# A change to a kernel

A Trainium2 kernel in raw Bass. Each change is traced through the code before it is run; then its result is given, and at the end why.

## The inputs

From the reference program:

~~~python
D_MODEL = 1024
BATCH = 1
SEQ = 128
DEPTH = 2
DEC_BATCH = 1
DEC_SEQ = 512
PAST_LEN = 128
GRID_W = 64
EPS = 1e-6
ROPE_BASE = 10000.0
Q_BLOCK = 128
N_BRANCH = 4
BRANCH_W = D_MODEL // 4
NA_HEADS = 4
NA_HEAD_DIM = 64
NA_KH = 8
NA_KW = 16
MLA_HEADS = 4
MLA_NOPE = 64
MLA_ROPE = 32
MLA_V = 64
MLA_Q_RANK = 384
MLA_KV_RANK = 256
DF_HEADS = 4
DF_HD = 32
DF_V = 64
SSM_HEADS = 4
SSM_P = 64
SSM_GROUPS = 2
SSM_N = 64
SSM_CONV = 3
SSM_CHUNK = 128
SSM_CONV_DIM = SSM_HEADS * SSM_P + 2 * SSM_GROUPS * SSM_N
N_EXPERTS = 16
EXPERT_FF = 1024
CAP_FACTOR = 2
IN_WIDTHS = (NA_HEADS * NA_HEAD_DIM, NA_HEADS * NA_HEAD_DIM, NA_HEADS * NA_HEAD_DIM,
             MLA_Q_RANK, MLA_KV_RANK, MLA_ROPE,
             DF_HEADS * 2 * DF_HD, DF_HEADS * 2 * DF_HD, DF_HEADS * DF_V,
             SSM_HEADS * SSM_P, SSM_HEADS * SSM_P, SSM_GROUPS * SSM_N, SSM_GROUPS * SSM_N, 2 * SSM_HEADS,
             N_BRANCH * D_MODEL)
IN_WIDTH = sum(IN_WIDTHS)
~~~

The reference program's inputs, by name, type and shape:

~~~text
x_prompt: float32 [1, 128, 1024]
x_sample: float32 [1, 512, 1024]
cache_na_k: float32 [1, 2, 128, 4, 64]
cache_na_v: float32 [1, 2, 128, 4, 64]
cache_mla_ckv: float32 [1, 2, 128, 256]
cache_mla_krope: float32 [1, 2, 128, 32]
cache_df_k: float32 [1, 2, 128, 4, 2, 32]
cache_df_v: float32 [1, 2, 128, 4, 64]
state_ssm: float32 [1, 2, 2, 4, 64, 64]
c: float32 [1, 1024]
c_ctx: float32 [1024]
mod_w: float32 [2, 1024, 6144]
mod_b: float32 [2, 6144]
norm1_g: float32 [2, 1024]
norm2_g: float32 [2, 1024]
w_in: float32 [2, 1024, 7080]
na_rel_bias: float32 [2, 4, 15, 31]
mla_q_norm_g: float32 [2, 384]
mla_kv_norm_g: float32 [2, 256]
mla_w_uq: float32 [2, 384, 384]
mla_w_ukv: float32 [2, 256, 512]
df_lambda: float32 [2, 4, 32]
df_subln_g: float32 [2, 64]
ssm_conv_w: float32 [2, 3, 512]
ssm_conv_b: float32 [2, 512]
ssm_dt_bias: float32 [2, 2, 4]
ssm_a_log: float32 [2, 2, 4]
ssm_d: float32 [2, 4]
ssm_norm_g: float32 [2, 256]
w_branch: float32 [2, 4, 256, 1024]
w_out: float32 [2, 1024, 1024]
router_w: float32 [2, 1024, 16]
exp_w_gate: float32 [2, 16, 1024, 1024]
exp_w_up: float32 [2, 16, 1024, 1024]
exp_w_down: float32 [2, 16, 1024, 1024]
final_norm_g: float32 [1024]
~~~

## The kernel

This version passes the check below. Parts that the changes do not touch are left out, as marked.

~~~python
import math
from contextlib import ExitStack, contextmanager
import numpy as np
import concourse.bass as bass
from concourse import mybir
F32 = mybir.dt.float32
F32R = mybir.dt.float32r
ALU = mybir.AluOpType
ACT = mybir.ActivationFunctionType
AXX = mybir.AxisListType.X
P = 128
D = 1024
KD = D // P
SAMPLE, PROMPT, CTX = 512, 128, 128
T = SAMPLE + PROMPT
NT = T // P
KEYS = SAMPLE + CTX + PROMPT
OWN_P = SAMPLE + CTX
DEPTH = 2
GRID_W = 64
ROWS = SAMPLE // GRID_W
EPS = 1e-6
HEADS = 4
NE = 16
FF = 1024
CAP_S, CAP_P = 2 * SAMPLE // NE, 2 * PROMPT // NE
SLOTS = CAP_S + CAP_P
QR, KVR, ROPE = 384, 256, 32
# ... lines 29 to 34 left out
GROUPS = ((0, 0, SAMPLE), (1, SAMPLE, T))
class Count:
    def __init__(self, sem):
        self.sem, self.n = sem, 0
# ... lines 39 to 42 left out
    def link(self, eng, ins):
        self.mark(ins)
        eng.wait_ge(self.sem, self.n)
class Load:
    def __init__(self, sem):
        self.sem, self.n = sem, 0
# ... lines 49 to 58 left out
        def sem(name):
            s = own.enter_context(nc.semaphore(name))
            sems.append(s.num)
            return s
        def sb(name, shape, dt=F32):
            return own.enter_context(nc.sbuf_tensor(name, shape, dt))
        block = ExitStack()
# ... lines 66 to 69 left out
def layer_row(ap, layer):
    names = " ".join(f"d{i}" for i in range(len(ap.shape) - 1))
    first, rest = ("d0", names.split(" ", 1)[1] if " " in names else "")
    return ap[bass.ds(layer, 1)].rearrange(f"l {names} -> (l {first}) {rest}".strip())
def chunk_columns(vec):
    return vec.rearrange("(c p) -> p c", p=P)
C_ID, C_LE, C_GE, C_ROT, C_BLK, C_ONE, C_SLOT, C_WIN = 0, 128, 256, 384, 512, 640, 768, 768 + SLOTS
# ... lines 77 to 94 left out
def build(nc, io):
    with ExitStack() as whole:
        def sb(name, shape, dt=F32):
            return whole.enter_context(nc.sbuf_tensor(name, shape, dt))
        g = {}
        g["ps"] = whole.enter_context(nc.psum_tensor("ps", [P, 8, 512], F32))
        g["cst"] = sb("cst", [P, C_END])
# ... lines 102 to 108 left out
        g["fin"] = sb("fin", [P, KD])
# ... lines 110 to 113 left out
        def tensor(scope, name, shape, dt=F32, side=None):
            g[name] = scope.enter_context(nc.sbuf_tensor(name, shape, dt, side=side))
        begin(nc, io, g)
        with nc.Fori(0, DEPTH) as layer:
            modulation(nc, io, g, layer)
            with ExitStack() as heads, ExitStack() as branches:
# ... lines 120 to 125 left out
                with ExitStack() as attn:
# ... lines 127 to 129 left out
                    tensor(attn, "cq", [P, 3, T])
# ... lines 131 to 137 stand in the diff
                tensor(branches, "merge_raw", MERGE_RAW, side="right")
# ... lines 139 to 143 left out
                tensor(moe, "expert_raw", EXPERT_RAW)
# ... lines 145 to 154 left out
IN_RAW, MERGE_RAW, EXPERT_RAW = [P, 2, KD, 2 * P + 4], [P, 2, KD + 2, 2 * P], [P, 4, KD, 512]
FEATURE_UNITS = FEATURE_CHUNKS // 2
# ... lines 157 to 162 left out
GATE_UNITS, OUT_UNITS = 4 * KD // 2, KD // 2
def merge_loads(i):
    return 32 if i < GATE_UNITS else 16
def load_merge(sp, io, g, layer, i):
# ... lines 167 to 173 left out
    else:
# ... lines 175 to 187 stand in the diff
        @block.sync
        def _(sp):
            start_loads.start(sp, g["cst"][:], io["cst"])
            start_loads.start(sp, g["x"][:], io["x"])
            start_loads.start(sp, g["cond"][:], io["cond"])
            start_loads.start(sp, g["fin"][:], io["fin"])
            sp.wait_ge(start_loads.sem, start_loads.total)
def modulation(nc, io, g, layer):
    ps, vec, mod, cst = g["ps"], g["vec"], g["mod"], g["cst"]
    NCH, RAW, SPLIT, KH = 12, 4, 4, KD // 2
    with stage(nc) as (block, sem, sb):
# ... lines 199 to 211 left out
        src = layer_row(io["mod_w"], layer).rearrange("(k p) n -> p k n", p=P)
        @block.sync
        def _(sp):
            for n in range(NCH):
                if n >= RAW:
                    sp.wait_ge(w_lo_ready, 2 * (n - RAW + 1))
                sp.dma_start(raw[:, n % RAW], src[:, :, n * 512:(n + 1) * 512]).then_inc(w_loaded[n % RAW], 16)
                if n == 0:
                    sp.dma_start(vec[:], layer_row(io["vec"], layer)).then_inc(vec_loaded, 16)
        @block.scalar
        def _(act):
            act.activation(th[:], g["cond"][:], ACT.Tanh, scale=0.5).then_inc(tanh_done, 1)
            for n in range(NCH):
                act.wait_ge(w_loaded[n % RAW], 16 * (n // RAW + 1))
                for i in (2 * n, 2 * n + 1):
                    if i >= SPLIT:
                        act.wait_ge(half_done, i - SPLIT + 1)
                    act.activation(whi[:, i % SPLIT], raw[:, n % RAW, KH * (i % 2):KH * (i % 2 + 1)], ACT.Copy).then_inc(w_hi_ready, 1)
# ... lines 230 to 252 left out
        def _(v):
# ... lines 254 to 271 left out
            silu.link(v, v.tensor_tensor(mod[:], ps[:, 7, 0:96].rearrange("p (a b) -> p a b", b=2),
                                         vec[:, V_MODB:V_MODB + 48].unsqueeze(2).broadcast_to([P, 48, 2]), ALU.add))
            for gs, first, gain in ((g["gs1"], 8, V_N1), (g["gs2"], 32, V_N2)):
                silu.mark(v.scalar_tensor_tensor(
                    out=gs[:], in0=mod[:, first:first + 8, :], scalar=1.0,
                    in1=vec[:, gain:gain + 8].unsqueeze(2).broadcast_to([P, KD, 2]), op0=ALU.add, op1=ALU.mult))
def norm(nc, g, name, gain, shift, fetch=None):
    ps, x, h, cst = g["ps"], g["x"], g["h"], g["cst"]
    with stage(nc) as (block, sem, sb):
        sq = sb(name + "_sq", [P, 4, T])
        ms = sb(name + "_ms", [P, T])
        root = sb(name + "_root", [P, T])
        rstd = sb(name + "_rstd", [P, T])
        xn = sb(name + "_xn", [P, 4, T])
        sq_ready, sq_used, ms_ready, root_ready, rstd_ready, xn_ready, h_ready = (
            sem(name + s) for s in ("_sq_ready", "_sq_used", "_ms_ready", "_root_ready", "_rstd_ready", "_xn_ready", "_h_ready"))
        if fetch:
            @block.sync
            def _(sp):
                fetch(sp)
        @block.scalar
        def _(act):
            for k in range(KD):
                if k >= 4:
                    act.wait_ge(sq_used, k - 3)
                act.activation(sq[:, k % 4], x[:, k], ACT.Square).then_inc(sq_ready, 1)
            act.wait_ge(ms_ready, 1)
            act.activation(root[:], ms[:], ACT.Sqrt).then_inc(root_ready, 1)
            for k in range(KD):
                act.wait_ge(xn_ready, k + 1)
                for grp, a, b in GROUPS:
                    if shift is None:
                        last = act.activation(h[:, k, a:b], xn[:, k % 4, a:b], ACT.Copy)
                    else:
                        last = act.activation(h[:, k, a:b], xn[:, k % 4, a:b], ACT.Identity,
                                              bias=shift[:, k, grp:grp + 1], scale=gain[:, k, grp:grp + 1])
                last.then_inc(h_ready, 1)
        @block.tensor
        def _(pe):
            for k in range(KD):
                pe.wait_ge(sq_ready, k + 1)
                pe.matmul(ps[:, 0, :], cst[:, C_ONE:C_ONE + P], sq[:, k % 4, 0:SAMPLE], start=(k == 0), stop=(k == KD - 1))
                pe.matmul(ps[:, 1, 0:PROMPT], cst[:, C_ONE:C_ONE + P], sq[:, k % 4, SAMPLE:T],
                          start=(k == 0), stop=(k == KD - 1)).then_inc(sq_used, 1)
        @block.vector
        def _(v):
            v.wait_ge(sq_used, KD)
            v.tensor_scalar(ms[:], ps[:, 0:2].rearrange("p a b -> p (a b)")[:, 0:T], 1.0 / D, EPS, ALU.mult, ALU.add).then_inc(ms_ready, 1)
            v.wait_ge(root_ready, 1)
            v.reciprocal(rstd[:], root[:]).then_inc(rstd_ready, 1)
            v.wait_ge(rstd_ready, 1)
            for k in range(KD):
                if k >= 4:
                    v.wait_ge(h_ready, k - 3)
                if shift is None:
                    v.scalar_tensor_tensor(out=xn[:, k % 4], in0=x[:, k], scalar=gain[:, k:k + 1], in1=rstd[:],
                                           op0=ALU.mult, op1=ALU.mult).then_inc(xn_ready, 1)
                else:
                    v.tensor_tensor(xn[:, k % 4], x[:, k], rstd[:], ALU.mult).then_inc(xn_ready, 1)
def projections(nc, io, g, layer):
    ps, h = g["ps"], g["h"]
    kt, qt, v_sb, sx, sz = g["kt"], g["qt"], g["v"], g["sx"], g["sz"]
    raw, raw_loaded = g["in_raw"], g["in_raw_loaded"]
    RAW, SPLIT, WV = 2, 2, IN_RAW[3]
    NU = FEATURE_UNITS + 2
# ... lines 337 to 361 left out
        def _(sp):
            ctx.start(sp, kt[:, :, SAMPLE:OWN_P], layer_row(io["ctx_k"], layer))
            ctx.start(sp, v_sb[:, 4, :], layer_row(io["ctx_v"], layer))
            for i in range(RAW, NU):
                sp.wait_ge(w_lo_ready, i - RAW + 1)
                load_in(sp, io, g, layer, i)
            sp.wait_ge(ctx_loaded, ctx.total)
# ... lines 369 to 423 left out
            def split_lo(i):
                v.wait_ge(w_hi_ready, i + 1)
                n = width(i)
                v.tensor_tensor(wlo[:, i % SPLIT, :, 0:n], raw[:, i % RAW, :, 0:n],
                                whi[:, i % SPLIT, :, 0:n].bitcast(F32), ALU.subtract).then_inc(w_lo_ready, 1)
# ... lines 429 to 436 left out
            def split_hi(i):
                act.wait_ge(raw_loaded[i % RAW], layer * (16 * NU // RAW) + 16 * (i // RAW + 1))
                if i >= SPLIT:
                    act.wait_ge(chunk_done, 2 * (i - SPLIT + 1))
                n = width(i)
                act.activation(whi[:, i % SPLIT, :, 0:n], raw[:, i % RAW, :, 0:n], ACT.Copy).then_inc(w_hi_ready, 1)
# ... lines 443 to 448 left out
        def _(pool):
            pool.memset(sx[:, :, 0:1], 0.0)
            pool.memset(sx[:, :, SX_S + SAMPLE:SX_P], 0.0)
            pool.memset(sx[:, :, SXW - 1:SXW], 0.0).then_inc(pads, 1)
def latent_heads(nc, io, g, layer):
    ps, cst, vec, kt, qt, cq = g["ps"], g["cst"], g["vec"], g["kt"], g["qt"], g["cq"]
    qn, qr, kn, mv = g["qn"], g["qr"], g["kn"], g["mv"]
    SPLIT = ((0, SAMPLE, 0), (SAMPLE, T, OWN_P))
    def pair(b, n=T):
        return ps[:, b:b + 2].rearrange("p a b -> p (a b)")[:, 0:n]
    with stage(nc) as (block, sem, sb):
# ... lines 460 to 467 stand in the diff
        up = Load(sem("up_weights_loaded"))
# ... lines 469 to 474 stand in the diff
        for c in range(3):
            dst = qn[:, c, :] if c < 2 else qr[:]
# ... lines 477 to 484 left out
        NU = len(units)
        rots = [kt[:, K_KR, 0:SAMPLE], qt[:, 2, 0:SAMPLE], qt[:, 3, 0:SAMPLE],
# ... lines 487 to 498 stand in the diff
                act.activation(sq[:, c, :], cq[:, c, :], ACT.Square)
            for c in range(2):
                for a, z, ka in SPLIT:
# ... lines 502 to 508 stand in the diff
                    act.activation(dst, pair(2 * (i % 3), z), ACT.Copy).then_inc(up_copied, 1)
# ... lines 510 to 541 left out
        def _(v):
            def rotate(r):
# ... lines 544 to 547 left out
                v.tensor_tensor(xc[:, r % 2], buf, cst[:, C_COS:C_COS + SAMPLE], ALU.mult).then_inc(rotated, 1)
                v.tensor_tensor(xs[:, r % 2], ps[:, 6 + r % 2, :], cst[:, C_SIN:C_SIN + SAMPLE], ALU.mult).then_inc(rotated, 1)
                v.wait_ge(rotated, 3 * r + 2)
                v.tensor_tensor(buf, xc[:, r % 2], xs[:, r % 2], ALU.add).then_inc(rotated, 1)
# ... lines 552 to 562 stand in the diff
            for c in range(2):
                for a, z, ka in SPLIT:
                    dst = kt[:, K_CKV + c, ka:ka + z - a]
                    normed.mark(v.scalar_tensor_tensor(out=dst, in0=dst, scalar=vec[:, V_KVG + c:V_KVG + c + 1],
                                                       in1=rstd[:, 1, a:z], op0=ALU.mult, op1=ALU.mult))
            for r in range(3, len(rots)):
# ... lines 569 to 575 stand in the diff
        for hd in range(HEADS):
# ... lines 577 to 594 left out
    NU = len(units)
# ... lines 596 to 602 left out
    def out_place(u):
        x = units[u]
        lo = 64 * (x["hd"] % 2)
# ... lines 606 to 612 stand in the diff
        mx = sb("row_max", [P, 2])
# ... lines 614 to 621 left out
        sub = sb("sub_gain", [P, 1])
# ... lines 623 to 637 stand in the diff
                x = units[u]
                if u >= 2:
                    pe.wait_ge(exp_done, u - 1)
# ... lines 641 to 709 left out
        def _(v):
            lam = vec[:, V_LAM:V_LAM + 128].rearrange("p (a b d) -> p a b d", a=2, b=2)
            chain.link(v, v.tensor_tensor(lp[:], lam[:, :, 0, :], lam[:, :, 1, :], ALU.mult))
            v.tensor_reduce(ls[:], lp[:], AXX, ALU.add).then_inc(lam_sum_ready, 1)
            chain.mark(v.tensor_scalar(sub[:], vec[:, V_SUB:V_SUB + 1], vec[:, V_LI + 1:V_LI + 2], None, ALU.mult))
# ... lines 715 to 724 stand in the diff
                v.wait_ge(scores_done, u + 1)
                if u >= 2:
                    v.wait_ge(exp_done, u - 1)
                src = scores(u, n)
# ... lines 729 to 733 left out
                    chain.link(v, v.tensor_scalar(biased[:, u % 2, SAMPLE:n], src[:, SAMPLE:n], x["scale"], None, ALU.mult))
# ... lines 735 to 738 left out
            def normalise(u):
# ... lines 740 to 749 left out
                else:
                    v.tensor_scalar(prob[:, u % 3, 0:n], prob[:, u % 3, 0:n], r, None, ALU.mult).then_inc(prob_ready, 1)
            def copy_out(u):
                if units[u]["last"]:
                    v.wait_ge(out_done, outs[u] + 1)
# ... lines 755 to 766 stand in the diff
            v.wait_ge(df_root_ready, 1)
            chain.link(v, v.reciprocal(droot[:], droot[:]))
            chain.mark(v.scalar_tensor_tensor(out=br[:, DF], in0=br[:, DF], scalar=sub[:, 0:1], in1=droot[:],
                                              op0=ALU.mult, op1=ALU.mult))
def ssm(nc, io, g, layer):
    ps, cst, vec, sx, sz, br = g["ps"], g["cst"], g["vec"], g["sx"], g["sz"], g["br"]
# ... lines 773 to 775 left out
    with stage(nc) as (block, sem, sb):
# ... lines 777 to 799 left out
        chain = Count(sem("ssm_vector_chain"))
# ... lines 801 to 807 left out
        def _(sp):
            sp.dma_start(state[:, 0], layer_row(io["state"], layer)).then_inc(state_loaded, 16)
            for i in range(MERGE_RAW[1]):
                load_merge(sp, io, g, layer, i)
            sp.wait_ge(y_added, 2 * NS)
            sp.dma_start(layer_row(io["new_state"], layer), state[:, 1]).then_inc(state_out, 16)
            sp.wait_ge(state_out, 16)
# ... lines 815 to 907 left out
        def _(v):
# ... lines 909 to 912 left out
            for c in range(4):
# ... lines 914 to 916 left out
                ins = v.scalar_tensor_tensor(out=xc[:, c], in0=sx[:, c, 2:2 + CW], scalar=w[2], in1=xc[:, c], op0=ALU.mult, op1=ALU.add)
# ... lines 918 to 1012 left out
    ps, x, h, br, mod = g["ps"], g["x"], g["h"], g["br"], g["mod"]
    raw, raw_loaded = g["merge_raw"], g["merge_raw_loaded"]
    RAW, SPLIT, PER = 2, 2, 2
    NU = GATE_UNITS + OUT_UNITS
# ... lines 1017 to 1021 left out
    def pair(b):
        return ps[:, b:b + 2, 0:HALF]
    def halves(a):
        return a.rearrange("p (a b) -> p a b", a=2)
# ... lines 1026 to 1032 left out
        th = sb("gate_tanh", [P, 3, T])
# ... lines 1034 to 1041 left out
        chain = Count(sem("merge_vector_chain"))
# ... lines 1043 to 1051 left out
        def _(sp):
            for i in range(RAW, NU):
                sp.wait_ge(w_lo_ready, PER * (i - RAW + 1))
                load_merge(sp, io, g, layer, i)
# ... lines 1056 to 1135 left out
            def split_lo(c):
                v.wait_ge(w_hi_ready, c + 1)
                (lo, src), (hi, _) = chunk_weights(wlo, c), chunk_weights(whi, c)
                v.tensor_tensor(lo, src, hi.bitcast(F32), ALU.subtract).then_inc(w_lo_ready, 1)
# ... lines 1140 to 1172 left out
def router(nc, io, g, layer):
    ps, cst, h, htok, pos, aff = g["ps"], g["cst"], g["h"], g["htok"], g["pos"], g["aff"]
    with stage(nc) as (block, sem, sb):
# ... lines 1176 to 1187 left out
        slot = sb("slot", [NE, T])
        rw_loaded, rows_done, rows_copied, logits_done, tok_turned, tok_copied, arg_ready, exp_done, aff_ready, aff_turned, slot_ready, slot_turned = (
# ... lines 1190 to 1192 left out
        chain = Count(sem("router_vector_chain"))
        @block.sync
# ... lines 1195 to 1201 stand in the diff
            for t in range(NT):
# ... lines 1203 to 1206 left out
        def _(pool):
            pool.memset(zero[:], 0.0).then_inc(zero_ready, 1)
# ... lines 1209 to 1236 left out
        def _(act):
            act.wait_ge(arg_ready, 1)
            act.activation(e[:], e[:], ACT.Exp).then_inc(exp_done, 1)
            for t in range(NT):
                act.wait_ge(tok_turned, t + 1)
                act.activation(htok[:, t, :], ps[:, 2 * (t % 2):2 * (t % 2) + 2].rearrange("p a b -> p (a b)"),
                               ACT.Copy).then_inc(tok_copied, 1)
# ... lines 1244 to 1270 left out
class LoopCount:
    def __init__(self, sem, i, per, base=0):
        self.sem, self.i, self.per, self.base, self.n = sem, i, per, base, 0
    def mark(self, ins):
        self.n += 1
        ins.then_inc(self.sem, 1)
    def link(self, eng, ins):
        self.mark(ins)
        eng.wait_ge(self.sem, self.i * self.per + (self.base + self.n))
def choose(nc, io, g):
    ps, cst, htok, pos, aff = g["ps"], g["cst"], g["htok"], g["pos"], g["aff"]
    rows, weight = g["rows"], g["weight"]
    with stage(nc) as (block, sem, sb):
# ... lines 1284 to 1304 left out
        def _(pe):
            pe.wait_ge(info_ready, 2)
            for e in range(NE):
# ... lines 1308 to 1310 left out
                                     start=(t == 0), stop=(t == NT - 1))
# ... lines 1312 to 1353 stand in the diff
            def gather(e):
                pool.indirect_dma_start(out=xe[:, e % 2, :], out_offset=None, in_=io["tok_rows"],
                                        in_offset=bass.IndirectOffsetOnAxis(rows[:, e:e + 1], 0)).then_inc(xe_loaded[e % 2], 16)
# ... lines 1357 to 1359 left out
            for e in range(NE):
                if e + 2 < NE:
                    pool.wait_ge(xe_turned, e + 1)
                    gather(e + 2)
                pool.wait_ge(ye_ready, e + 1)
                pool.indirect_dma_start(out=io["sum_rows"], out_offset=bass.IndirectOffsetOnAxis(rows[:, e:e + 1], 0),
                                        in_=ye[:, e % 2, :], in_offset=None, compute_op=ALU.add).then_inc(rows_added, 16)
                pool.wait_ge(rows_added, layer * (16 * NE) + 16 * (e + 1))
# ... lines 1368 to 1374 stand in the diff
                                        cst[0:SLOTS, C_ID:C_ID + SLOTS])
# ... lines 1376 to 1478 stand in the diff
    with stage(nc) as (block, sem, sb):
# ... lines 1480 to 1483 left out
        def _(sp):
            for t in range(NT):
                sp.dma_start(tok[:, t, :], io["sum_rows"][t * P:(t + 1) * P, :]).then_inc(loaded[t], 16)
# ... lines 1487 to 1497 left out
        def _(v):
            for t in range(NT):
                grp = int(t == NT - 1)
                v.wait_ge(tok_turned, t + 1)
                for k in range(KD):
                    dst = x[:, k, t * P:(t + 1) * P]
                    last = v.scalar_tensor_tensor(out=dst, in0=ps[:, 2 * (t % 4) + k // 4, (k % 4) * P:(k % 4 + 1) * P],
                                                  scalar=mod[:, 40 + k, grp:grp + 1], in1=dst, op0=ALU.mult, op1=ALU.add)
                last.then_inc(x_added, 1)
def finish(nc, io, g):
    norm(nc, g, "nf", g["fin"], None)
    with stage(nc) as (block, sem, sb):
        y_out = sem("y_out")
        @block.sync
        def _(sp):
            sp.dma_start(io["y"], g["h"][:]).then_inc(y_out, 16)
            sp.wait_ge(y_out, 16)
def constants():
    c = np.zeros((P, C_END), np.float32)
    i, j = np.arange(P)[:, None], np.arange(P)[None, :]
    c[:, C_ID:C_ID + P] = i == j
# ... lines 1519 to 1538 left out
def lay_out(a):
    L = DEPTH
# ... lines 1541 to 1559 left out
    part = lambda first, n: w[:, :, first:first + n]
# ... lines 1561 to 1578 left out
    bias = np.zeros((L, P, HEADS, 16, GRID_W), rel.dtype)
# ... lines 1580 to 1587 left out
def collect(r):
    y, nk, nv, ns = (np.asarray(r[f"out_{n}"]) for n in OUTS)
    L = DEPTH
# ... lines 1591 to 1602 left out
    io = {n: nc.dram_tensor(f"in_{n}", a.shape, mybir.dt.from_np(a.dtype), kind="ExternalInput").ap() for n, a in arrays.items()}
    for n, shape in OUTS.items():
        io[n] = nc.dram_tensor(f"out_{n}", shape, F32, kind="ExternalOutput").ap()
    for n in ("tok_rows", "sum_rows"):
        io[n] = nc.dram_tensor(n, (T, D), F32).ap()
# ... lines 1608 to 1610 left out
~~~

## The check

Each version is built for the chip and then run in the instruction-level simulator with its race detector on. The run must end, and the outputs must be finite and agree with the reference within bounds. A version can fail by a data race, a semaphore race, a deadlock, NaN or inf, wrong values, a read of memory that it has not written, or a refusal by the build. The simulator fills memory that was never written with NaN and refuses most reads of bytes that still belong to an earlier tile.

## Change 1, to the kernel above

~~~diff
--- before.py
+++ after.py
@@ -131,7 +131,8 @@
                     projections(nc, io, g, layer)
                     in_weights.close()
                     tensor(branches, "br", [P, 4, 2, T], side="right")
-                    for name, shape in (("qn", [P, 2, T]), ("qr", [P, T]), ("kn", [P, 2, KEYS]), ("mv", [P, 6, 256])):
+                    for name, shape in (("qn", [P, 2, T]), ("qr", [P, T]), ("kn", [P, 2, KEYS]), ("mv", [P, 6, 256]),
+                                        ("bias", [P, HEADS, 16, GRID_W])):
                         tensor(attn, name, shape)
                     latent_heads(nc, io, g, layer)
                     attention(nc, io, g, layer)
@@ -175,13 +176,12 @@
         c = (i - GATE_UNITS) * W
         sp.dma_start(raw[:, 0:KD], layer_row(io["w_out"], layer).rearrange("(k p) n -> p k n", p=P)[:, :, c:c + W]).then_inc(loaded, 16)
 EXPERT_UNITS = 6
-def load_expert(sp, io, g, layer, e, j, u):
-    i = EXPERT_UNITS * j + u
-    src = io[("exp_w_gate", "exp_w_up", "exp_w_down")[u // 2]][bass.ds(layer, 1)]
+def load_expert(sp, io, g, layer, e, matrix, half, slot):
+    src = io[("exp_w_gate", "exp_w_up", "exp_w_down")[matrix]][bass.ds(layer, 1)]
     src = src[:, e:e + 1] if isinstance(e, int) else src[:, bass.ds(e, 1)]
-    half = slice((u % 2) * 512, (u % 2 + 1) * 512)
-    sp.dma_start(g["expert_raw"][:, i % 4], src.rearrange("l e (k p) n -> p (l e k) n", p=P)[:, :, half]).then_inc(
-        g["expert_raw_loaded"][i % 4], 16)
+    columns = slice(half * 512, (half + 1) * 512)
+    sp.dma_start(g["expert_raw"][:, slot], src.rearrange("l e (k p) n -> p (l e k) n", p=P)[:, :, columns]).then_inc(
+        g["expert_raw_loaded"][slot], 16)
 def begin(nc, io, g):
     with stage(nc) as (block, sem, sb):
         start_loads = Load(sem("start_loads"))
@@ -460,8 +460,6 @@
         wuq = sb("wuq", [P, 3, 384])
         wukv = sb("wukv", [P, 2, 512])
         sq = sb("lat_sq", [P, 5, T])
-        ms = sb("lat_ms", [P, 2, T])
-        root = sb("lat_root", [P, 2, T])
         rstd = sb("lat_rstd", [P, 2, T])
         xc = sb("rot_cos", [P, 2, SAMPLE])
         xs = sb("rot_sin", [P, 2, SAMPLE])
@@ -469,6 +467,7 @@
         sq_ready, sums_done, ms_ready, root_ready, out_done = (
             sem(n) for n in ("lat_sq_ready", "lat_sums_done", "lat_ms_ready", "lat_root_ready", "prompt_out_done"))
         normed = Count(sem("lat_normed"))
+        bias_loaded, bias_ready = sem("bias_loaded"), sem("bias_ready")
         up_done, up_copied, turned, rotated = (
             sem(n) for n in ("up_done", "up_copied", "turned", "rotated"))
         units = []
@@ -487,12 +486,19 @@
                 kt[:, K_DF, 0:SAMPLE], kt[:, K_DF + 1, 0:SAMPLE], qr[:, 0:SAMPLE]]
         @block.sync
         def _(sp):
+            sp.dma_start(g["bias"][:], layer_row(io["bias"], layer)).then_inc(bias_loaded, 16)
             up.start(sp, wuq[:], layer_row(io["w_uq"], layer).rearrange("(k p) n -> p k n", p=P))
             up.start(sp, wukv[:], layer_row(io["w_ukv"], layer).rearrange("(k p) n -> p k n", p=P))
             sp.wait_ge(normed.sem, 1 + 3 + 4)
             sp.dma_start(layer_row(io["new_k"], layer), kt[:, :, OWN_P:KEYS]).then_inc(out_done, 16)
             sp.dma_start(layer_row(io["new_v"], layer), g["v"][:, 5, :]).then_inc(out_done, 16)
             sp.wait_ge(out_done, 32)
+        @block.gpsimd
+        def _(pool):
+            pool.wait_ge(bias_loaded, 16)
+            flat = g["bias"][:].rearrange("p a b c -> p (a b) c")
+            pool.tensor_tensor(flat, flat, cst[:, C_WIN:C_WIN + GRID_W].unsqueeze(1).broadcast_to([P, HEADS * 16, GRID_W]),
+                               ALU.add).then_inc(bias_ready, 1)
         @block.scalar
         def _(act):
             for c in range(3):
@@ -502,7 +508,7 @@
                     last = act.activation(sq[:, 3 + c, a:z], kt[:, K_CKV + c, ka:ka + z - a], ACT.Square)
             last.then_inc(sq_ready, 1)
             act.wait_ge(ms_ready, 2)
-            act.activation(root[:], ms[:], ACT.Sqrt).then_inc(root_ready, 1)
+            act.activation(rstd[:], rstd[:], ACT.Sqrt).then_inc(root_ready, 1)
             for i in range(NU):
                 act.wait_ge(up_done, i + 1)
                 for dst, a, z in units[i][0]:
@@ -552,11 +558,11 @@
             rotate(0)
             rotate(1)
             v.wait_ge(sums_done, 1)
-            v.tensor_scalar(ms[:, 0, :], pair(0), 1.0 / QR, EPS, ALU.mult, ALU.add).then_inc(ms_ready, 1)
-            v.tensor_scalar(ms[:, 1, :], pair(2), 1.0 / KVR, EPS, ALU.mult, ALU.add).then_inc(ms_ready, 1)
+            v.tensor_scalar(rstd[:, 0, :], pair(0), 1.0 / QR, EPS, ALU.mult, ALU.add).then_inc(ms_ready, 1)
+            v.tensor_scalar(rstd[:, 1, :], pair(2), 1.0 / KVR, EPS, ALU.mult, ALU.add).then_inc(ms_ready, 1)
             rotate(2)
             v.wait_ge(root_ready, 1)
-            normed.link(v, v.reciprocal(rstd[:], root[:]))
+            normed.link(v, v.reciprocal(rstd[:], rstd[:]))
             for c in range(3):
                 normed.mark(v.scalar_tensor_tensor(out=cq[:, c, :], in0=cq[:, c, :], scalar=vec[:, V_QG + c:V_QG + c + 1],
                                                    in1=rstd[:, 0, :], op0=ALU.mult, op1=ALU.mult))
@@ -569,7 +575,7 @@
                 rotate(r)
 def attention(nc, io, g, layer):
     ps, cst, vec, kt, qt, br = g["ps"], g["cst"], g["vec"], g["kt"], g["qt"], g["br"]
-    qn, qr, kn, mv, vv = g["qn"], g["qr"], g["kn"], g["mv"], g["v"]
+    qn, qr, kn, mv, vv, bias = g["qn"], g["qr"], g["kn"], g["mv"], g["v"], g["bias"]
     NA, MLA, DF = range(3)
     units = []
     for branch in (NA, MLA, DF):
@@ -606,7 +612,6 @@
         return (br[lo:lo + 64, x["branch"], x["hd"] // 2, x["t"] * P:(x["t"] + 1) * P],
                 ps[lo:lo + 64, 6 + outs[u] % 2, 0:P])
     with stage(nc) as (block, sem, sb):
-        bias = sb("na_bias", [P, HEADS, 16, GRID_W])
         biased = sb("biased_scores", [P, 2, OWN_P])
         prob = sb("prob", [P, 3, OWN_P])
         pt = sb("prob_turned", [P, 2, OWN_P])
@@ -623,15 +628,12 @@
         dsq = sb("df_sq", [P, 2, T])
         dms = sb("df_ms", [P, 2, T])
         droot = sb("df_root", [P, 2, T])
-        (bias_loaded, bias_ready, lam_sum_ready, lam_exp_ready, scores_done, neg_max_ready, exp_done, prob_ready,
+        (lam_sum_ready, lam_exp_ready, scores_done, neg_max_ready, exp_done, prob_ready,
          turned, turned_copied, out_done, out_copied, df_sq_ready, df_sums_done, df_ms_ready, df_root_ready) = (
-            sem(n) for n in ("bias_loaded", "bias_ready", "lam_sum_ready", "lam_exp_ready", "scores_done",
+            sem(n) for n in ("lam_sum_ready", "lam_exp_ready", "scores_done",
                              "neg_max_ready", "exp_done", "prob_ready", "prob_turned_done", "turned_copied", "out_done",
                              "out_copied", "df_sq_ready", "df_sums_done", "df_ms_ready", "df_root_ready"))
         chain = Count(sem("attention_vector_chain"))
-        @block.sync
-        def _(sp):
-            sp.dma_start(bias[:], layer_row(io["bias"], layer)).then_inc(bias_loaded, 16)
         @block.tensor
         def _(pe):
             def score(u):
@@ -715,10 +717,6 @@
             v.wait_ge(lam_exp_ready, 1)
             chain.link(v, v.tensor_tensor(ld[:], le[:, 1:2], le[:, 0:1], ALU.subtract))
             chain.link(v, v.tensor_tensor(neglam[:], ld[:], vec[:, V_LI:V_LI + 1], ALU.subtract))
-            v.wait_ge(bias_loaded, 16)
-            flat = bias[:].rearrange("p a b c -> p (a b) c")
-            chain.link(v, v.tensor_tensor(flat, flat, cst[:, C_WIN:C_WIN + GRID_W].unsqueeze(1).broadcast_to(
-                [P, HEADS * 16, GRID_W]), ALU.add))
             def maximum(u):
                 x = units[u]
                 n = x["keys"][1] - x["keys"][0]
@@ -755,12 +753,12 @@
                     dst, src = out_place(u)
                     v.tensor_copy(dst, src).then_inc(out_copied, 1)
             for i in range(NU + 4):
+                if i < NU:
+                    maximum(i)
                 if 1 <= i <= NU:
                     normalise(i - 1)
                 if i >= 4:
                     copy_out(i - 4)
-                if i < NU:
-                    maximum(i)
             v.wait_ge(df_sums_done, 1)
             v.tensor_scalar(dms[:], ps[:, 0:4].rearrange("p (a b) c -> p a (b c)", a=2)[:, :, 0:T], 1.0 / 64, EPS,
                             ALU.mult, ALU.add).then_inc(df_ms_ready, 1)
@@ -1195,7 +1193,7 @@
         def _(sp):
             sp.dma_start(rw[:], layer_row(io["router_w"], layer).rearrange("(k p) n -> p k n", p=P)).then_inc(rw_loaded, 16)
             for u in range(EXPERT_RAW[1]):
-                load_expert(sp, io, g, layer, 0, 0, u)
+                load_expert(sp, io, g, layer, 0, u // 2, u % 2, u)
             sp.wait_ge(zero_ready, 1)
             for t in range(NT):
                 sp.dma_start(io["sum_rows"][t * P:(t + 1) * P, :], zero[:]).then_inc(rows_out, 16)
@@ -1312,42 +1310,63 @@
                 last.then_inc(picked, 1)
 def experts(nc, io, g, layer):
     ps, cst, rows, weight = (g[n] for n in ("ps", "cst", "rows", "weight"))
-    UNITS, RAW, SPLIT, KH = 6, 4, 4, KD // 2
+    RAW, SPLIT, KH = EXPERT_RAW[1], 4, KD // 2
+    GATE, UP, DOWN = range(3)
+    UNITS, LEAD = EXPERT_UNITS, 2
+    UP0, NEXT0, DOWN0 = 0, 2, 4
     raw, raw_loaded = g["expert_raw"], g["expert_raw_loaded"]
     def pair(b, rows_, n):
         return ps[0:rows_, b:b + 2].rearrange("p a b -> p (a b)")[:, 0:n]
     def turned(b):
         return ps[:, b:b + 2, 0:4 * SLOTS]
+    def part(j, u):
+        return UNITS * j + LEAD + u
+    def halves(e, u):
+        return e * (2 * UNITS) + 2 * (LEAD + u)
     with stage(nc) as (block, sem, sb):
         whi = sb("w_hi", [P, SPLIT, KH, 512], F32R)
         wlo = sb("w_lo", [P, SPLIT, KH, 512], F32R)
-        xe = sb("xe", [SLOTS, 2, D])
-        xhi = sb("xe_hi", [P, KD, SLOTS], F32R)
-        xlo = sb("xe_lo", [P, KD, SLOTS], F32R)
-        hid = sb("hid", [SLOTS, FF])
+        xhi = sb("xe_hi", [P, 2, KD, SLOTS], F32R)
+        xlo = sb("xe_lo", [P, 2, KD, SLOTS], F32R)
         hhi = sb("hid_hi", [P, KD, SLOTS], F32R)
         hlo = sb("hid_lo", [P, KD, SLOTS], F32R)
-        ye = sb("ye", [SLOTS, 2, D])
+        place = g["h"][0:SLOTS].rearrange("p a b -> p (a b)")
+        xe = place[:, 0:2 * D].rearrange("p (a b) -> p a b", a=2)
+        ye = place[:, 2 * D:4 * D].rearrange("p (a b) -> p a b", a=2)
+        hid = place[:, 4 * D:4 * D + FF]
         xe_loaded, rows_added = g["xe_loaded"], g["rows_added"]
-        (split_free, hi_ready, lo_ready, xe_turned, xhi_ready, xlo_ready, gate_tanh, hid_ready,
+        (split_free, hi_ready, lo_ready, xe_turned, xhi_ready, xlo_ready, gate_tanh, gated, hid_ready,
          hid_turned, hhi_ready, hlo_ready, ye_free, ye_ready, down_free) = (
             sem("exp_" + n) for n in (
-                "split_free", "hi_ready", "lo_ready", "xe_turned", "xhi_ready", "xlo_ready",
-                "gate_tanh", "hid_ready", "hid_turned", "hhi_ready", "hlo_ready", "ye_free", "ye_ready", "down_free"))
-        chain_sem = sem("exp_vector_chain")
+                "split_free", "hi_ready", "lo_ready", "xe_turned", "xhi_ready", "xlo_ready", "gate_tanh", "gated",
+                "hid_ready", "hid_turned", "hhi_ready", "hlo_ready", "ye_free", "ye_ready", "down_free"))
         def each_pair(eng, body):
             with eng.Fori(0, NE // 2 - 1) as q:
                 for j in range(2):
-                    body(q * 2 + j, q, j, False)
+                    body(q * 2 + j, q, j, False, False)
             for j in range(2):
-                body(NE - 2 + j, NE // 2 - 1, j, j == 1)
+                body(NE - 2 + j, NE // 2 - 1, j, j == 0, j == 1)
         @block.sync
         def _(sp):
-            def expert(e, q, j, last_one):
-                for u in range(UNITS - RAW if last_one else UNITS):
-                    sp.wait_ge(lo_ready, e * (2 * UNITS) + 2 * (u + 1))
-                    ahead = u + RAW
-                    load_expert(sp, io, g, layer, e + ahead // UNITS, (j + ahead // UNITS) % 2, ahead % UNITS)
+            def load(e, matrix, half, slot):
+                load_expert(sp, io, g, layer, e, matrix, half, slot)
+            def expert(e, q, j, before_last, last_one):
+                if last_one:
+                    return
+                for u in range(UNITS):
+                    sp.wait_ge(lo_ready, halves(e, u + 1))
+                    slot = part(j, u) % RAW
+                    if u < NEXT0:
+                        load(e, DOWN, u, slot)
+                    elif u < DOWN0:
+                        load(e + 1, UP, u - NEXT0, slot)
+                    elif before_last:
+                        load(e + 1, DOWN, u - DOWN0, slot)
+                    else:
+                        load(e + 2, GATE, u - DOWN0, slot)
+            for u in range(LEAD):
+                sp.wait_ge(lo_ready, 2 * (u + 1))
+                load(1, GATE, u, u)
             each_pair(sp, expert)
         @block.gpsimd
         def _(pool):
@@ -1368,7 +1387,7 @@
                 pool.sem_inc(ye_free, 1)
         @block.tensor
         def _(pe):
-            def turn_tokens(e, q, j):
+            def turn_tokens(q, j):
                 pe.wait_ge(xe_loaded[j], layer * (8 * NE) + (q * 16 + 16))
                 for k in range(KD):
                     last = pe.transpose(ps[:, 4 + k // 4, (k % 4) * SLOTS:(k % 4 + 1) * SLOTS], xe[:, j, k * P:(k + 1) * P],
@@ -1376,103 +1395,135 @@
                 last.then_inc(xe_turned, 1)
             def unit(e, j, u, bank, hi, lo):
                 for kh in range(2):
-                    s = (2 * (UNITS * j + u) + kh) % SPLIT
-                    pe.wait_ge(lo_ready, e * (2 * UNITS) + (2 * u + kh + 1))
+                    s = (2 * part(j, u) + kh) % SPLIT
+                    pe.wait_ge(lo_ready, halves(e, u) + (kh + 1))
                     for k in range(KH * kh, KH * kh + KH):
                         w = k % KH
                         pe.matmul(ps[0:SLOTS, bank, :], hi[:, k, :], whi[:, s, w, :], start=(k == 0), stop=False)
                         pe.matmul(ps[0:SLOTS, bank, :], hi[:, k, :], wlo[:, s, w, :], start=False, stop=False)
                         last = pe.matmul(ps[0:SLOTS, bank, :], lo[:, k, :], whi[:, s, w, :], start=False, stop=(k == KD - 1))
                     last.then_inc(split_free, 1)
-            def expert(e, q, j, last_one):
-                pe.wait_ge(xlo_ready, e + 1)
-                for u in range(4):
-                    unit(e, j, u, u, xhi, xlo)
-                if not last_one:
-                    turn_tokens(e + 1, q + 1 if j else q, 1 - j)
+            def turn_hidden(e):
                 pe.wait_ge(hid_ready, e + 1)
                 pe.wait_ge(down_free, e + 1)
                 for k in range(KD):
                     last = pe.transpose(ps[:, 6 + k // 4, (k % 4) * SLOTS:(k % 4 + 1) * SLOTS], hid[:, k * P:(k + 1) * P],
                                         cst[0:SLOTS, C_ID:C_ID + SLOTS])
                 last.then_inc(hid_turned, 1)
+            def expert(e, q, j, before_last, last_one):
+                for i in range(2):
+                    unit(e, j, UP0 + i, 2 + i, xhi[:, j], xlo[:, j])
+                if last_one:
+                    turn_hidden(e)
+                else:
+                    pe.wait_ge(xlo_ready, e + 2)
+                    pe.wait_ge(gated, e + 1)
+                    unit(e, j, NEXT0, 0, xhi[:, 1 - j], xlo[:, 1 - j])
+                    turn_hidden(e)
+                    unit(e, j, NEXT0 + 1, 1, xhi[:, 1 - j], xlo[:, 1 - j])
                 pe.wait_ge(hlo_ready, e + 1)
-                for u in (4, 5):
-                    unit(e, j, u, 2 + u, hhi, hlo)
+                for i in range(2):
+                    unit(e, j, (NEXT0 if last_one else DOWN0) + i, 6 + i, hhi, hlo)
+                if not (before_last or last_one):
+                    turn_tokens(q + 1, j)
             pe.sem_inc(split_free, SPLIT)
-            turn_tokens(0, 0, 0)
+            turn_tokens(0, 0)
+            pe.wait_ge(xlo_ready, 1)
+            for i in range(LEAD):
+                unit(0, 0, i - LEAD, i, xhi[:, 0], xlo[:, 0])
+            turn_tokens(0, 1)
             each_pair(pe, expert)
         @block.scalar
         def _(act):
             def split_hi(e, q, j, u):
-                if u == UNITS:
-                    e, q, j, u = e + 1, q + j, 1 - j, 0
-                i = UNITS * j + u
+                i = part(j, u)
                 act.wait_ge(raw_loaded[i % RAW], layer * (16 * NE * UNITS // RAW) + (q * (16 * 2 * UNITS // RAW) + 16 * (i // RAW + 1)))
                 for kh in range(2):
-                    act.wait_ge(split_free, e * (2 * UNITS) + (2 * u + kh + 1))
+                    act.wait_ge(split_free, halves(e, u) + (kh + 1))
                     act.activation(whi[:, (2 * i + kh) % SPLIT], raw[:, i % RAW, KH * kh:KH * kh + KH], ACT.Copy).then_inc(hi_ready, 1)
-            def tokens_hi(e):
-                act.wait_ge(xe_turned, e + 1)
-                act.activation(xhi[:].rearrange("p (a b) c -> p a (b c)", a=2), turned(4), ACT.Copy).then_inc(xhi_ready, 1)
-            def expert(e, q, j, last_one):
-                for u in (1, 2, 3):
-                    split_hi(e, q, j, u)
-                act.wait_ge(split_free, e * (2 * UNITS) + (SPLIT + 4))
-                act.activation(hid[:], pair(0, SLOTS, FF), ACT.Tanh, scale=0.5).then_inc(gate_tanh, 1)
-                split_hi(e, q, j, 4)
-                split_hi(e, q, j, 5)
+            def tokens_hi(nth, j):
+                act.wait_ge(xe_turned, nth)
+                act.activation(xhi[:, j].rearrange("p (a b) c -> p a (b c)", a=2), turned(4), ACT.Copy).then_inc(xhi_ready, 1)
+            def gate(multiplied):
+                act.wait_ge(split_free, multiplied + SPLIT)
+                act.activation(hid, pair(0, SLOTS, FF), ACT.Tanh, scale=0.5).then_inc(gate_tanh, 1)
+            def expert(e, q, j, before_last, last_one):
+                if not last_one:
+                    split_hi(e, q, j, NEXT0)
+                    split_hi(e, q, j, NEXT0 + 1)
+                    split_hi(e, q, j, DOWN0)
                 act.wait_ge(hid_turned, e + 1)
                 act.activation(hhi[:].rearrange("p (a b) c -> p a (b c)", a=2), turned(6), ACT.Copy).then_inc(hhi_ready, 1)
                 if not last_one:
-                    tokens_hi(e + 1)
+                    split_hi(e, q, j, DOWN0 + 1)
+                    gate(halves(e, DOWN0))
                     split_hi(e, q, j, UNITS)
-                act.wait_ge(split_free, e * (2 * UNITS) + (SPLIT + 2 * UNITS))
+                    split_hi(e, q, j, UNITS + 1)
+                    if before_last:
+                        split_hi(e, q, j, UNITS + 2)
+                        split_hi(e, q, j, UNITS + 3)
+                act.wait_ge(split_free, halves(e, DOWN0 if last_one else UNITS) + SPLIT)
                 act.wait_ge(ye_free, e + 1)
                 act.activation(ye[:, j, :], pair(6, SLOTS, D), ACT.Copy, scale=weight[:, bass.ds(e, 1)] if not isinstance(e, int)
                                else weight[:, e:e + 1]).then_inc(ye_ready, 1)
                 act.sem_inc(down_free, 1)
+                if not (before_last or last_one):
+                    tokens_hi(e + 3, j)
             act.sem_inc(down_free, 1)
-            tokens_hi(0)
-            split_hi(0, 0, 0, 0)
+            tokens_hi(1, 0)
+            for u in range(-LEAD, 0):
+                split_hi(0, 0, 0, u)
+            split_hi(0, 0, 0, UP0)
+            split_hi(0, 0, 0, UP0 + 1)
+            gate(2 * LEAD)
+            tokens_hi(2, 1)
             each_pair(act, expert)
         @block.vector
         def _(v):
             def split_lo(e, j, u):
-                if u == UNITS:
-                    e, j, u = e + 1, 1 - j, 0
-                i = UNITS * j + u
+                i = part(j, u)
                 for kh in range(2):
                     s = (2 * i + kh) % SPLIT
-                    v.wait_ge(hi_ready, e * (2 * UNITS) + (2 * u + kh + 1))
+                    v.wait_ge(hi_ready, halves(e, u) + (kh + 1))
                     v.tensor_tensor(wlo[:, s], raw[:, i % RAW, KH * kh:KH * kh + KH], whi[:, s].bitcast(F32),
                                     ALU.subtract).then_inc(lo_ready, 1)
-            def tokens_lo(e):
-                v.wait_ge(xhi_ready, e + 1)
-                v.tensor_tensor(xlo[:].rearrange("p (a b) c -> p a (b c)", a=2), turned(4),
-                                xhi[:].bitcast(F32).rearrange("p (a b) c -> p a (b c)", a=2), ALU.subtract).then_inc(xlo_ready, 1)
-            def expert(e, q, j, last_one):
-                chain = LoopCount(chain_sem, e, 1)
-                for u in (1, 2, 3):
-                    split_lo(e, j, u)
-                v.wait_ge(gate_tanh, e + 1)
-                chain.link(v, v.scalar_tensor_tensor(out=hid[:], in0=hid[:], scalar=1.0, in1=pair(0, SLOTS, FF),
-                                                     op0=ALU.add, op1=ALU.mult))
-                split_lo(e, j, 4)
-                v.wait_ge(split_free, e * (2 * UNITS) + (SPLIT + 8))
-                v.scalar_tensor_tensor(out=hid[:], in0=hid[:], scalar=0.5, in1=pair(2, SLOTS, FF),
+            def tokens_lo(nth, j):
+                v.wait_ge(xhi_ready, nth)
+                v.tensor_tensor(xlo[:, j].rearrange("p (a b) c -> p a (b c)", a=2), turned(4),
+                                xhi[:, j].bitcast(F32).rearrange("p (a b) c -> p a (b c)", a=2), ALU.subtract).then_inc(xlo_ready, 1)
+            def gate(nth):
+                v.wait_ge(gate_tanh, nth)
+                v.scalar_tensor_tensor(out=hid, in0=hid, scalar=1.0, in1=pair(0, SLOTS, FF), op0=ALU.add, op1=ALU.mult).then_inc(gated, 1)
+            def expert(e, q, j, before_last, last_one):
+                if not last_one:
+                    split_lo(e, j, NEXT0)
+                v.wait_ge(split_free, halves(e, NEXT0) + SPLIT)
+                v.wait_ge(gated, e + 1)
+                v.scalar_tensor_tensor(out=hid, in0=hid, scalar=0.5, in1=pair(2, SLOTS, FF),
                                        op0=ALU.mult, op1=ALU.mult).then_inc(hid_ready, 1)
+                if not last_one:
+                    split_lo(e, j, NEXT0 + 1)
+                    split_lo(e, j, DOWN0)
                 v.wait_ge(hhi_ready, e + 1)
                 v.tensor_tensor(hlo[:].rearrange("p (a b) c -> p a (b c)", a=2), turned(6),
                                 hhi[:].bitcast(F32).rearrange("p (a b) c -> p a (b c)", a=2), ALU.subtract).then_inc(hlo_ready, 1)
                 if not last_one:
-                    tokens_lo(e + 1)
-                split_lo(e, j, 5)
-                if not last_one:
+                    split_lo(e, j, DOWN0 + 1)
+                    gate(e + 2)
                     split_lo(e, j, UNITS)
-                assert chain.n == chain.per
-            tokens_lo(0)
-            split_lo(0, 0, 0)
+                    split_lo(e, j, UNITS + 1)
+                    if before_last:
+                        split_lo(e, j, UNITS + 2)
+                        split_lo(e, j, UNITS + 3)
+                    else:
+                        tokens_lo(e + 3, j)
+            tokens_lo(1, 0)
+            for u in range(-LEAD, 0):
+                split_lo(0, 0, u)
+            split_lo(0, 0, UP0)
+            split_lo(0, 0, UP0 + 1)
+            gate(1)
+            tokens_lo(2, 1)
             each_pair(v, expert)
 def add_experts(nc, io, g):
     ps, cst, x, mod = g["ps"], g["cst"], g["x"], g["mod"]
~~~

### Trace

1. Hunks in order.
- Layer scope: a new `bias` tensor, [P, 4, 16, 64] F32, 16 KiB per partition, in `attn`.
- `load_expert`: arguments become matrix, half, slot.
- `latent_heads`: `ms` and `root` go (10 KiB) and `rstd` serves all three roles. The bias DMA and the window add move here, on sync and gpsimd.
- `attention`: the local bias, its DMA and its add go. `maximum(i)` moves ahead of `normalise(i-1)` and `copy_out(i-4)`.
- `router`: the four preloads use the new arguments.
- `experts`: new unit order, doubled `xhi`/`xlo`, `xe`/`ye`/`hid` placed in `h`, new `gated`, banks 0-1 gate, 2-3 up, 4-5 tokens, 6-7 hidden and down.

2. `rstd` in place. Vector writes both rows with `ms_ready` to 2. Scalar waits for 2, takes Sqrt and raises `root_ready`. Vector waits, then `normed.link` waits on the reciprocal before its reads. Each handoff has a wait, and each output equals its input exactly.

3. Bias. The sync DMA raises `bias_loaded` to 16 and Pool waits for 16. Both operands are SBUF F32, so Pool may use them. Does anything wait on `bias_ready`? Nothing does; attention is a later stage, and the stage's closing lines are left out. The tensor is in `attn`, so it outlives the stage. Latent space grows by about 6 KiB, and the total cannot be formed from printed lines.

4. Attention order. At i=2 Vector runs `maximum(2)`, waiting `scores_done` 3 and `exp_done` 1, then `normalise(1)`. exp(2) may now overlap `normalise(1)`. `prob` has three slots (2 against 1) and `row_max` two (0 against 1). exp(u+2), which reuses a DF pair's older slot, needs `maximum(u+2)`, still behind `normalise(u)`. The row-sum buffer and the PE loop order are left out, so a clash or cycle there is not shown. The last `maximum` is i=NU-1, and the drain iterations keep their order.

5. Weight slots. Global unit G = 6e+2+u. Preloads fill slots 0-3 with gate and up of expert 0. The lead then loads gate 1 into slots 0-1 after `lo_ready` 2 and 4, for G=4,5. Expert 0: u=0,1 load down 0 into slots 2,3 (G=6,7); u=2,3 load up 1 (G=8,9); u=4,5 load gate 2 (G=10,11). For e=14, u=4,5 load down 15, which expert 15 reads at `NEXT0`. Loads number 4+2+90=96, 24 per slot, so 384 per layer, the printed stride. At e=7 (q=3, j=1), u=6 gives i=14: 3q+4=13, matching G//4+1 for G=50.

6. Split slots. Half H waits for `split_free` H+1 with 4 credits, so half H-4 is complete. Raw is reused only after `lo_ready`. At e=15 the vector wait is halves(15,2)+4=192, met by 188 halves plus 4. The final scalar wait is 196, met by 192 plus 4.

7. Is there a cycle in a middle expert? Scalar's `split_hi(DOWN0)` needs PE's unit `NEXT0`, which runs before `turn_hidden`. PE then needs `hid_ready`, which Vector issues directly after `split_lo(NEXT0)`. `DOWN0+1` needs `NEXT0+1`, whose low half precedes Vector's `hhi_ready` wait. At e=14, `UNITS+2/+3` need the two up units of 15, fed by `UNITS/UNITS+1`. No cycle.

8. Tokens. Prologue turns 1 and 2 fill slots 0 and 1; expert e later issues `tokens_hi(e+3, j)` for expert e+2. PE waits `xlo_ready` e+2 before overwriting banks 4-5 at the end of e. Its turn follows the up units that read `xhi[:, j]`, and matmuls complete in order. `turn_tokens(q+1, j)` needs `xe_loaded` at 16(q+2), 128 at the last, e=13. Pool issues gather e+2 before waiting for `ye_ready` e+1, so it is not stuck behind this expert.

9. `h` placement. `h` holds 8*640=5120 floats: 2048+2048+1024 uses exactly all of it, on 80 partitions. Router stages precede this one and the next norm rewrites `h`. Printed expert code has no other reader of `h`. Pool fully writes `xe`, scalar fully writes `hid` and `ye`.

10. PSUM. Gate of e+1 enters banks 0-1 after `gated` e+1, which follows both tanh and multiply. Up of e+1 enters 2-3 after PE waited `hid_ready` e+1. The new tanh waits for both `NEXT0` units and follows `hid_turned`, protecting `hid`. Vector waits `gated` before its own second multiply. Down enters 6-7 after `hlo_ready`.

11. Who holds `turn_hidden(e)` off banks 6-7 while scalar copies `ye(e-1)`? `down_free` comes from `act.sem_inc(down_free, 1)`, separate from the activation. The Trainium skill's PSUM page says a sequencer-only increment may fire before earlier engine work finishes. For e up to 14, scalar's `NEXT0` split follows that copy in its FIFO, and `hi_ready` reaches PE through `lo_ready`, which orders it by completion. For e=15 those splits run before `ye(14)`, so only `down_free` remains.

12. How near is that pair? After its last split for e=14, scalar makes a 1024-element copy. Vector has low-half subtractions of 2048 elements each and the 1024-element hidden multiply before `hid_ready` 16. PE must also see `down_free`, issued behind the copy. The copy would normally finish first, but this is a margin rather than an order. Whether `sem_inc` releases earlier work on its engine in the detector is not shown.

13. Weighing. Counts, slots, buffers and waits balance through the last expert. The riskiest new access is PE's transpose of expert 15 into banks 6-7 against the copy of `ye(14)`, held by `pe.wait_ge(down_free, e + 1)` alone. If `sem_inc` does not carry completion, a data race is met there first. The hidden attention lines are the smaller doubt. The forecast leans to a pass, with a race as the main alternative.

Verdict before the run: it passes the check (chance of passing: 66 in 100).

### Result

The version failed with a data race.

~~~text
PsumBankConflict: PSUM bank conflict (core 0): PE WRITE(ps) and the earlier Activation READ(ps) both use PSUM bank 6, partitions 0-31, and nothing orders them: the earlier instruction is Activation instruction #693 and engine PE is only synchronized with Activation instructions through #692.
Prior Instruction I-10751 : ACT Activation wait:S[exp_ye_free]>=15 out=[dt.float32@h_set+2048:[[5120, 80], [1, 1024]]] in=[dt.float32@ps_set+3072:[[4096, 80], [1, 1024]], 0, dt.float32@weight_set+14:[[16, 80], [1, 1]], 0] func=ActivationFunctionType.Copy  update:S[exp_ye_ready]++1
Current Instruction I-10436 :  PE Matmult wait:S[exp_down_free]>=16 out=[dt.float32@ps_set+3072:[[4096, 128], [1, 80]]] in=[dt.float32@cst_set:[[1943, 80], [1, 80]], dt.float32@h_set+4096:[[5120, 80], [1, 128]]] start_tensor_calc=True stop_tensor_calc=True is_transpose=True tile_size=(128, 128) tile_position=(0, 0) 
~~~

## Trying a fix

Step 11 found it: the PE Matmult at `exp_down_free` >= 16 is `turn_hidden(15)`, and Activation #693 at `exp_ye_free` >= 15 is the `ye(14)` copy from bank 6. A repair can use an increment made by the copy's completion; `ye_ready` already is one.

~~~diff
--- before.py
+++ after.py
@@ -1337,8 +1337,8 @@
         xe_loaded, rows_added = g["xe_loaded"], g["rows_added"]
         (split_free, hi_ready, lo_ready, xe_turned, xhi_ready, xlo_ready, gate_tanh, gated, hid_ready,
-         hid_turned, hhi_ready, hlo_ready, ye_free, ye_ready, down_free) = (
+         hid_turned, hhi_ready, hlo_ready, ye_free, ye_ready) = (
             sem("exp_" + n) for n in (
                 "split_free", "hi_ready", "lo_ready", "xe_turned", "xhi_ready", "xlo_ready", "gate_tanh", "gated",
-                "hid_ready", "hid_turned", "hhi_ready", "hlo_ready", "ye_free", "ye_ready", "down_free"))
+                "hid_ready", "hid_turned", "hhi_ready", "hlo_ready", "ye_free", "ye_ready"))
         def each_pair(eng, body):
             with eng.Fori(0, NE // 2 - 1) as q:
@@ -1406,5 +1406,5 @@
             def turn_hidden(e):
                 pe.wait_ge(hid_ready, e + 1)
-                pe.wait_ge(down_free, e + 1)
+                pe.wait_ge(ye_ready, e)
                 for k in range(KD):
                     last = pe.transpose(ps[:, 6 + k // 4, (k % 4) * SLOTS:(k % 4 + 1) * SLOTS], hid[:, k * P:(k + 1) * P],
@@ -1467,8 +1467,6 @@
                 act.activation(ye[:, j, :], pair(6, SLOTS, D), ACT.Copy, scale=weight[:, bass.ds(e, 1)] if not isinstance(e, int)
                                else weight[:, e:e + 1]).then_inc(ye_ready, 1)
-                act.sem_inc(down_free, 1)
                 if not (before_last or last_one):
                     tokens_hi(e + 3, j)
-            act.sem_inc(down_free, 1)
             tokens_hi(1, 0)
             for u in range(-LEAD, 0):
~~~

`ye_ready` at `e` means that copies 0 to `e - 1` have completed, so expert 15 waits for 15 and `ye(14)` is done. Expert 0 waits for 0 and needs no credit. Copy `e` follows the down units of `e`, so no cycle arises, and its uncounted increment comes after the wait. What remains is a second fault, in the second layer or in a left-out line, that this race hid; that weighs less than the repair. Chance of passing: 86 in 100.

The patched version passed the check.

The run confirms that the two accesses are now ordered and bears out the counts and waits of both layers, though the patched version was not run on a chip. The patch cures the fault: the wait now rests on the copy's own completion. It adds no order beyond that and gives up no part of the change. No run tested `ye_ready` without the removal of `down_free`, which was tidying.

## Why change 1 failed

The Trainium skill's page on PSUM gives the rule: a sequencer-only increment waits only for earlier work to be dispatched, so by itself it is not a completion signal; an increment on the engine instruction itself, or on a drain after it, is.

In the earlier kernel expert e+1's splits 1 to 3 and its tanh followed copy e on ScalarE, the last expert included, and carried its completion to PE. The change runs expert 15's splits and tanh before copy 14.

A chip is exposed too: an overlap raises `PSUM_COLLISION` and can spoil expert 14's output. No run shows whether the timing on a chip makes them overlap.

The trace in hindsight. Step 11 found the exact pair and cited the rule, then left `down_free` as what "remains". Step 12 went wrong: "The copy would normally finish first", and whether `sem_inc` releases earlier work "is not shown". The page cited in step 11 had already answered that for the chip, and the message shows that the detector takes no order from it either. An acknowledged lack of order is the failure, whatever the durations.

The margin also left out the copy's own gate, `act.wait_ge(ye_free, e + 1)`. The copy can be held by Pool, as the message's `wait:S[exp_ye_free]>=15` on the copy suggests.

Step 13 then called the waits balanced and forecast a pass. Setting `split_hi(e, q, j, UNITS + 3)` before the copy for `before_last`, beside `if not last_one` around the next splits, shows that no ScalarE engine instruction after copy 14 signals PE before `turn_hidden(15)`.

The slot, split and token counts in steps 5, 6 and 8 recount correctly, and the patched version passed with them unchanged.

To carry over. When a change moves an engine's work ahead of one of its memory accesses, check at every trip, the last included, whether a wait on a separate `sem_inc` is now the only order for another engine's conflicting access. With no wait for that access and no drain before it on its own engine, such an increment shows dispatch only, so a time margin does not close the race.
